# Zero-filling of the tail of the expert-output scratch in DRAM (`y_d`), and the semaphore counts that wait for it

A Trainium2 kernel in raw Bass, reviewed for correctness before it was run.

## The reference

~~~python
import math
import jax, jax.numpy as jnp
from jax import lax
import numpy as np
D_MODEL = 1024
BATCH = 1
SEQ = 512
DEPTH = 1
N_Q_HEADS = 16
N_KV_HEADS = 2
HEAD_DIM = 64
Q_GROUP = N_Q_HEADS // N_KV_HEADS
WINDOW = 128
BLOCK = 128
ATTN_W = N_Q_HEADS * HEAD_DIM
KV_W = N_KV_HEADS * HEAD_DIM
N_BUCKETS = 32
MAX_DISTANCE = 128
LRU_W = D_MODEL
LRU_BLOCKS = 8
LRU_BW = LRU_W // LRU_BLOCKS
CONV_W = 4
LRU_C = 8.0
N_EXPERTS = 16
N_GROUPS = 4
EXPERTS_PER_GROUP = N_EXPERTS // N_GROUPS
TOP_K = 2
EXPERT_FF = 512
ALPHA = (2 * DEPTH) ** 0.25
BETA = (8 * DEPTH) ** -0.25
LN_EPS = 1e-5
IN_SPLITS = (ATTN_W, KV_W, KV_W, LRU_W, LRU_W, D_MODEL, D_MODEL)
IN_W = sum(IN_SPLITS)
kernel_name = "hybrid_swa_rglru_grouped_moe_deepnorm_adaln"
def _layer_norm(x, g, b):
    xf = x.astype(jnp.float32)
    mu = xf.mean(-1, keepdims=True)
    var = jnp.square(xf - mu).mean(-1, keepdims=True)
    return ((xf - mu) * lax.rsqrt(var + LN_EPS) * g + b).astype(x.dtype)
def _t5_causal_bucket(dist):
    max_exact = N_BUCKETS // 2
    d = np.maximum(dist, 0)
    df = np.maximum(d, 1).astype(np.float32)
    large = max_exact + (np.log(df / max_exact) / math.log(MAX_DISTANCE / max_exact)
                         * (N_BUCKETS - max_exact)).astype(np.int32)
    large = np.minimum(large, N_BUCKETS - 1)
    return np.where(d < max_exact, d, large).astype(np.int32)
def _sliding_window_attention(q, k, v, rel_bias, sink):
    b, s, _ = q.shape
    nb = s // BLOCK
    q = q.reshape(b, nb, BLOCK, N_KV_HEADS, Q_GROUP, HEAD_DIM)
    def band(t):
        t = t.reshape(b, nb, BLOCK, N_KV_HEADS, HEAD_DIM)
        prev = jnp.pad(t[:, :-1], ((0, 0), (1, 0), (0, 0), (0, 0), (0, 0)))
        return jnp.concatenate([prev, t], axis=2)
    kb, vb = band(k), band(v)
    logits = jnp.einsum('bnqkgd,bnskd->bnkgqs', q, kb,
                        preferred_element_type=jnp.float32) * (HEAD_DIM ** -0.5)
    qi = np.arange(BLOCK)[:, None]
    sj = np.arange(2 * BLOCK)[None, :]
    dist = qi + BLOCK - sj
    in_window = (dist >= 0) & (dist < WINDOW)
    key_valid = (np.arange(nb)[:, None] * BLOCK - BLOCK + sj) >= 0
    mask = in_window[None] & key_valid[:, None, :]
    bias = rel_bias.astype(jnp.float32)[_t5_causal_bucket(dist)]
    bias = jnp.transpose(bias, (2, 0, 1)).reshape(N_KV_HEADS, Q_GROUP, BLOCK, 2 * BLOCK)
    logits = jnp.where(mask[None, :, None, None], logits + bias, -jnp.inf)
    sink_l = sink.astype(jnp.float32).reshape(N_KV_HEADS, Q_GROUP, 1, 1)
    m = jnp.maximum(logits.max(-1, keepdims=True), sink_l)
    p = jnp.exp(logits - m)
    probs = p / (p.sum(-1, keepdims=True) + jnp.exp(sink_l - m))
    out = jnp.einsum('bnkgqs,bnskd->bnqkgd', probs.astype(v.dtype), vb)
    return out.reshape(b, s, ATTN_W)
def _rg_lru(xb, conv_w, conv_b, wa, ba, wx, bx, lam):
    b, s, w = xb.shape
    xp = jnp.pad(xb, ((0, 0), (CONV_W - 1, 0), (0, 0)))
    xc = conv_b + sum(conv_w[j] * xp[:, j:j + s] for j in range(CONV_W))
    xh = xc.reshape(b, s, LRU_BLOCKS, LRU_BW)
    r = jax.nn.sigmoid(jnp.einsum('bshi,hij->bshj', xh, wa).reshape(b, s, w) + ba)
    i = jax.nn.sigmoid(jnp.einsum('bshi,hij->bshj', xh, wx).reshape(b, s, w) + bx)
    log_a = -LRU_C * r.astype(jnp.float32) * jax.nn.softplus(-lam.astype(jnp.float32))
    a = jnp.exp(log_a)
    inp = jnp.sqrt(-jnp.expm1(2.0 * log_a)) * (i * xc).astype(jnp.float32)
    def combine(lhs, rhs):
        a1, b1 = lhs
        a2, b2 = rhs
        return a1 * a2, a2 * b1 + b2
    _, h = lax.associative_scan(combine, (a, inp), axis=1)
    return h.astype(xb.dtype)
def _grouped_moe(u, router_w, router_b, w_gate, w_up, w_down):
    b, s, d = u.shape
    t = u.reshape(b * s, d)
    logits = jnp.dot(t, router_w, preferred_element_type=jnp.float32) + router_b.astype(jnp.float32)
    scores = jax.nn.softmax(logits, axis=-1)
    grouped = scores.reshape(-1, N_GROUPS, EXPERTS_PER_GROUP)
    group_score = lax.top_k(grouped, TOP_K)[0].sum(-1)
    g_sel = jnp.argmax(group_score, axis=-1)
    in_group = jnp.take_along_axis(grouped, g_sel[:, None, None], axis=1)[:, 0]
    w_top, i_top = lax.top_k(in_group, TOP_K)
    expert_idx = g_sel[:, None] * EXPERTS_PER_GROUP + i_top
    w_top = w_top / w_top.sum(-1, keepdims=True)
    combine = jnp.sum(jax.nn.one_hot(expert_idx, N_EXPERTS, dtype=jnp.float32)
                      * w_top[..., None], axis=1)
    h = jax.nn.silu(jnp.einsum('td,edf->tef', t, w_gate)) * jnp.einsum('td,edf->tef', t, w_up)
    h = h * combine[..., None].astype(h.dtype)
    out = jnp.einsum('tef,efd->td', h, w_down)
    return out.reshape(b, s, d)
def setup_inputs(seed: int = 0) -> dict:
    key = jax.random.key(seed)
    ks = jax.random.split(key, 24)
    def nrm(k, shape, scale):
        return jax.random.normal(k, shape, jnp.float32) * scale
    x = nrm(ks[0], (BATCH, SEQ, D_MODEL), 1.0)
    c = nrm(ks[1], (BATCH, D_MODEL), 1.0)
    ada_w = nrm(ks[2], (DEPTH, D_MODEL, 6 * D_MODEL), D_MODEL ** -0.5)
    ada_b = nrm(ks[3], (DEPTH, 6 * D_MODEL), 0.02)
    w_in = nrm(ks[4], (DEPTH, D_MODEL, IN_W), D_MODEL ** -0.5)
    v_lo = ATTN_W + KV_W
    w_in = w_in.at[:, :, v_lo:v_lo + KV_W].multiply(BETA)
    attn_sink = nrm(ks[5], (DEPTH, N_Q_HEADS), 0.5)
    rel_bias = nrm(ks[6], (N_BUCKETS, N_Q_HEADS), 0.5)
    conv_w = nrm(ks[7], (DEPTH, CONV_W, LRU_W), CONV_W ** -0.5)
    conv_b = nrm(ks[8], (DEPTH, LRU_W), 0.02)
    lru_wa = nrm(ks[9], (DEPTH, LRU_BLOCKS, LRU_BW, LRU_BW), LRU_BW ** -0.5)
    lru_ba = nrm(ks[10], (DEPTH, LRU_W), 0.02)
    lru_wx = nrm(ks[11], (DEPTH, LRU_BLOCKS, LRU_BW, LRU_BW), LRU_BW ** -0.5)
    lru_bx = nrm(ks[12], (DEPTH, LRU_W), 0.02)
    a_c = jax.random.uniform(ks[13], (DEPTH, LRU_W), jnp.float32, minval=0.9, maxval=0.999)
    a0 = a_c ** (1.0 / LRU_C)
    lru_lambda = jnp.log(a0) - jnp.log1p(-a0)
    w_out = nrm(ks[14], (DEPTH, D_MODEL, D_MODEL), D_MODEL ** -0.5 * BETA)
    ln1_g = 1.0 + nrm(ks[15], (DEPTH, D_MODEL), 0.02)
    ln1_b = nrm(ks[16], (DEPTH, D_MODEL), 0.02)
    router_w = nrm(ks[17], (D_MODEL, N_EXPERTS), D_MODEL ** -0.5)
    router_b = nrm(ks[18], (N_EXPERTS,), 0.01)
    moe_w_gate = nrm(ks[19], (DEPTH, N_EXPERTS, D_MODEL, EXPERT_FF), D_MODEL ** -0.5)
    moe_w_up = nrm(ks[20], (DEPTH, N_EXPERTS, D_MODEL, EXPERT_FF), D_MODEL ** -0.5)
    moe_w_down = nrm(ks[21], (DEPTH, N_EXPERTS, EXPERT_FF, D_MODEL), EXPERT_FF ** -0.5 * BETA)
    ln2_g = 1.0 + nrm(ks[22], (DEPTH, D_MODEL), 0.02)
    ln2_b = nrm(ks[23], (DEPTH, D_MODEL), 0.02)
    return {"x": x, "c": c, "ada_w": ada_w, "ada_b": ada_b, "w_in": w_in,
            "attn_sink": attn_sink, "rel_bias": rel_bias, "conv_w": conv_w, "conv_b": conv_b,
            "lru_wa": lru_wa, "lru_ba": lru_ba, "lru_wx": lru_wx, "lru_bx": lru_bx,
            "lru_lambda": lru_lambda, "w_out": w_out, "ln1_g": ln1_g, "ln1_b": ln1_b,
            "router_w": router_w, "router_b": router_b, "moe_w_gate": moe_w_gate,
            "moe_w_up": moe_w_up, "moe_w_down": moe_w_down, "ln2_g": ln2_g, "ln2_b": ln2_b}
def reference(x, c, ada_w, ada_b, w_in, attn_sink, rel_bias, conv_w, conv_b,
              lru_wa, lru_ba, lru_wx, lru_bx, lru_lambda, w_out, ln1_g, ln1_b,
              router_w, router_b, moe_w_gate, moe_w_up, moe_w_down, ln2_g, ln2_b):
    split_at = np.cumsum(IN_SPLITS)[:-1].tolist()
    c_act = jax.nn.silu(c)
    for l in range(DEPTH):
        mod = (c_act @ ada_w[l] + ada_b[l])[:, None, :]
        shift1, scale1, gate1, shift2, scale2, gate2 = jnp.split(mod, 6, axis=-1)
        u = x * (1.0 + scale1) + shift1
        q, k, v, lru_x, lru_gate, gate_a, gate_b = jnp.split(u @ w_in[l], split_at, axis=-1)
        y_a = _sliding_window_attention(q, k, v, rel_bias, attn_sink[l])
        y_b = _rg_lru(lru_x, conv_w[l], conv_b[l], lru_wa[l], lru_ba[l], lru_wx[l], lru_bx[l],
                      lru_lambda[l]) * jax.nn.gelu(lru_gate)
        y = jax.nn.sigmoid(gate_a) * y_a + jax.nn.sigmoid(gate_b) * y_b
        x = _layer_norm(ALPHA * x + gate1 * (y @ w_out[l]), ln1_g[l], ln1_b[l])
        u = x * (1.0 + scale2) + shift2
        f = _grouped_moe(u, router_w, router_b, moe_w_gate[l], moe_w_up[l], moe_w_down[l])
        x = _layer_norm(ALPHA * x + gate2 * f, ln2_g[l], ln2_b[l])
    return x
_drawn_inputs = setup_inputs
def setup_inputs(seed=0):
    import zlib
    import numpy as np
    out = dict(_drawn_inputs(seed))
    spreads = {}
    factors = {'attn_sink': 21.858,
     'lru_ba': 22.091,
     'lru_bx': 15.055,
     'ln2_g': 22.672,
     'ln2_b': 23.321,
     'router_b': 4.851,
     'rel_bias': 3.096}
    for name, (base, spread) in spreads.items():
        noise = np.random.default_rng([zlib.crc32(name.encode()), seed]).standard_normal(out[name].shape)
        drawn = base * np.exp(spread * noise) if base else spread * noise
        out[name] = __import__('jax').numpy.asarray(drawn.astype(out[name].dtype))
    for name, factor in factors.items():
        out[name] = (out[name] * factor).astype(out[name].dtype)
    return out
~~~

## The kernel before

This version passed the check below.

Parts that the change does not touch are left out, as marked.

~~~python
import math
from contextlib import ExitStack
import numpy as np
import concourse.bass as bass
from concourse import mybir
ALU = mybir.AluOpType
ACT = mybir.ActivationFunctionType
AX = mybir.AxisListType
F32 = mybir.dt.float32
F32R = mybir.dt.float32r
I32 = mybir.dt.int32
U32 = mybir.dt.uint32
P = 128
D = 1024
KT = D // P
T = 512
NT = T // P
NQ, HD = 16, 64
WIN = 128
NBUCKET, MAXDIST = 32, 128
NE, GRP, EPG = 16, 4, 4
FF = 512
FT = FF // P
ALPHA = 2 ** 0.25
EPS = 1e-5
LRU_C = 8.0
MASKED = -1e30
COL_Q, COL_K, COL_V, COL_LX = 0, 1024, 1152, 1280
COL_LG, COL_GA, COL_GB = 2304, 3328, 4352
TILES = ([("k", 0, COL_K), ("v", 0, COL_V)]
# ... lines 31 to 35 left out
NPROJ = len(TILES)
AT = {(kind, i): s for s, (kind, i, _) in enumerate(TILES)}
NSLOT = NPROJ + 1
SPLITS = ([[s + 2] for s in range(39)] + [[41, 42], [43, 44], [45, 46], [47, 48], [49]])
NU = 16
START = [13 + (3 * n) // 2 for n in range(NU)]
UNIT_AT = {s: n for n, s in enumerate(START)}
# ... lines 43 to 45 left out
SUB = 32
NOVER = 31
NBLK = NE + NOVER
TCOL = NBLK + 5
NSLOTS = 3
C_ID, C_LOW, C_HOT, C_TOK, C_EXP, C_LT, C_GT, C_COLG, C_SEL, C_END = 0, 128, 256, 640, 644, 660, 676, 692, 693, 709
C_IOTA, C_ROW, C_FLIP = C_END, C_END + 64, C_END + 64 + P
FIRST, MORE, LAST, NUM = 0, NE, 2 * NE, 3 * NE
def constants():
# ... lines 55 to 74 left out
    c[:, C_SEL:C_SEL + NE] = np.arange(P)[:, None] % 32 == np.arange(NE)[None]
    c[:, C_COLG] = np.arange(P) // SUB
    c[:, C_IOTA:C_IOTA + 64] = np.arange(64)
    c[:, C_FLIP:C_FLIP + P] = np.eye(P)[::-1]
    c[:, C_ROW:C_ROW + P] = np.arange(P) % SUB
    return c
def hybrid_layer(nc, x, c, ada_w, ada_b, w_in, attn_sink, rel_bias, conv_w, conv_b, lru_wa, lru_ba,
                 lru_wx, lru_bx, lru_lambda, w_out, ln1_g, ln1_b, router_w, router_b, moe_w_gate,
                 moe_w_up, moe_w_down, ln2_g, ln2_b, consts, out):
    def dram(name, shape, dt=F32):
        return nc.dram_tensor(name, shape, dt, kind="Internal").ap()
    bias_vec_d = dram("bias_vec_d", [NQ, 384])
    mod_d = dram("mod_d", [2, 4, 512])
    u2_d = dram("u2_d", [T, D])
    y_d = dram("y_d", [(NBLK + 4) * SUB, D])
    ctx = ExitStack()
    with ctx:
# ... lines 92 to 102 left out
        KB = 1024
        R_S = region(5 * KB + 768)
        R_A = region(16 * KB)
        R_B = region(16 * KB)
        R_W = region(36 * KB)
        R_Q = region(16 * KB)
        R_U = region(32 * KB)
        R_Y = region(16 * KB)
        R_Z = region(32 * KB)
        R_T = region(38 * KB)
# ... lines 113 to 202 left out
        ln1row, _ = at(R_T + 12 * KB, "ln1row", [P, 2, 512])
        zrow, _ = at(R_Z, "zrow", [P, D])
        woh, wol = [], []
        for k in range(KT):
# ... lines 207 to 267 left out
        xgs, o = at(o, "xgs", [P, 256])
        xs, o = at(o, "xs", [P, 2, 4, SUB])
        hsil, o = at(o, "hsil", [P, 256])
        h_sb, o = at(o, "h_sb", [P, 256])
        hT, o = at(o, "hT", [P, 2, 2, SUB])
        ysb = [at(R_W + 32 * KB + KB * i, f"ysb{i}", [P, 256])[0] for i in range(4)]
        gate2r, o = at(o, "gate2r", [P, D])
        g1r, o = at(o, "g1r", [P, D])
        b1r, o = at(o, "b1r", [P, D])
        assert o <= R_T + 38 * KB
        g2r, _ = at(R_A + 8 * KB, "g2r", [P, D])
        be2r, _ = at(R_A + 12 * KB, "be2r", [P, D])
        fsum = small("fsum", [P, NT, 3])
        fin = [[at(home + 4 * KB * i, f"fin{i}{j}", [P, D])[0] for j, home in enumerate((R_Q, R_U + 16 * KB, R_Y))]
               for i in range(NT)]
        psum = ctx.enter_context(nc.psum_tensor("psum", [P, 8, 512], F32))
        bank = [psum[:, i, :] for i in range(8)]
        scores = psum[:, 2:4, :].rearrange("p a (b s) -> p a b s", b=2)
        ptps = psum[:, 4:6, :].rearrange("p a (b h q) -> p a b h q", b=2, h=2)
        XB = (1, 2, 3, 5)
        def sem(name):
            return ctx.enter_context(nc.semaphore(name))
        const_in, param_in, small_in = (sem(n) for n in ("const_in", "param_in", "small_in"))
        x_in = [sem(f"x_in{c}") for c in range(2)]
        ada1_sem = [sem(f"ada1_in{j}") for j in range(8)]
        ada2_sem = [sem(f"ada2_in{j}") for j in range(A2_BUFS)]
        raw_in = [sem(f"raw_in{i}") for i in range(3)]
        gu_in = [[sem(f"gu_in{i}_{half}") for half in range(2)] for i in range(NSLOTS)]
        dn_in = [sem(f"dn_in{i}") for i in range(NSLOTS)]
        gath = [sem(f"gath{i}") for i in range(2)]
        iota_in = sem("iota_in")
        bias_dma, bias_in0, bias_in1, flip_in = sem("bias_dma"), sem("bias_in0"), sem("bias_in1"), sem("flip_in")
        late_in = sem("late_in")
        bias_in = [bias_in0, bias_in1]
        lruw_in, mod2_out, rows_in, x1_in = (sem(n) for n in ("lruw_in", "mod2_out", "rows_in", "x1_in"))
        ln1_in = sem("ln1_in")
        u2_st = [sem(f"u2_st{i}") for i in range(2)]
        y_st = [sem(f"y_st{i}") for i in range(4)]
        out_st = sem("out_st")
        fgather = [sem(f"fgather{i}") for i in range(NT)]
        names = """setup_done pcol_ps bvec_ps xT_ps u_even u_odd mod1_ps mod1_sb u_hi u_lo split_hi split_lo proj_ps evac
            pcol_sb exp_small dve_order c_done bvec_sb conv_done lr_ps li_ps er_done ti_done
            ix_done ta_done m2_done sqrt_done h_done sc_ps mod1_row logit_done exp_done pt_ps pt_sb o_ps pn_done
            ya_done sq_done g_arg g_tanh gelu_done yb_done y_done y_hi y_lo ada2_used
            mod2_raw mod2_row wout_ps ln_sqrt_in ln_sqrt x1_done u2_done u2T_ps u2T_sb part_ps part_sb logits_ps
            rt_exp_in rt_exp m_done pos_ps ctrl_done pool_went pe_went y_zero z_done idx_ready onehots idx_ps
            fin_a fin_z fin_s fin_sqrt xT_m_ps xgs_rdy xs_rdy gu_ps silu_done h_done_m
            hT_ps hT_sb d_ps y_ev fin_n fin_out v_ps v_sb idn_done pool_in t_done""".split()
        S = {n: sem(n) for n in names}
        block = ctx.enter_context(nc.Block())
        w_in_v = w_in[0].rearrange("(k p) n -> p k n", p=P)
        ada_v = ada_w[0].rearrange("(p j) n -> p j n", j=8)
        wg_v = moe_w_gate[0].rearrange("e (p k) f -> e p k f", p=P)
        wu_v = moe_w_up[0].rearrange("e (p k) f -> e p k f", p=P)
        wd_v = moe_w_down[0].rearrange("e (a p c) n -> e p a c n", p=P, c=2)
        u2_g = u2_d.rearrange("t (j n) -> (t j) n", j=4)
        y_v = y_d.rearrange("r (g n) -> g r n", g=4)
        def load_gate_up(sp, e, slot, half):
            ks = slice(4 * half, 4 * half + 4)
            for m, v in enumerate((wg_v, wu_v)):
                sp.dma_start(wgu[slot][m][:, ks, :], v[e][:, ks, :]).then_inc(gu_in[slot][half], 16)
        def load_down(sp, e, slot):
            for half in range(2):
                sp.dma_start(wdn[slot][:, 2 * half:2 * half + 2, :], wd_v[e][:, half, :, :]).then_inc(dn_in[slot], 16)
        @block.sync
        def _(sp):
            for j in range(8):
                sp.dma_start(ada1[:, j, :], ada_v[:, j, 0:2 * D]).then_inc(ada1_sem[j], 16)
            x_v = x[0].rearrange("(t p) n -> p t n", p=P)
            for q in range(2):
                sp.dma_start(x_sb[:, :, 512 * q:512 * q + 512], x_v[:, :, 512 * q:512 * q + 512]).then_inc(x_in[q], 16)
            def load_tile(t):
                if t >= 3:
                    sp.wait_ge(S["split_lo"], t - 2)
                if t < NPROJ:
                    col = TILES[t][2]
                    sp.dma_start(raw[t % 3][:, :].rearrange("p (k n) -> p k n", k=KT),
                                 w_in_v[:, :, col:col + P]).then_inc(raw_in[t % 3], 16)
                else:
                    k = t - NPROJ
                    sp.dma_start(raw[t % 3][:, :], w_out[0, k * P:(k + 1) * P, :]).then_inc(raw_in[t % 3], 16)
            for t in range(3):
                load_tile(t)
            sp.wait_ge(S["bvec_sb"], 1)
            sp.dma_start(bias_vec_d, bvec[:, :]).then_inc(bias_dma, 16)
            sp.wait_ge(bias_dma, 16)
            def load_bias(hg):
                if hg >= 2:
                    sp.wait_ge(S["logit_done"], 4 * (hg - 1))
                for par in range(2):
                    src = bass.AP(bias_vec_d.tensor, (4 * hg + par) * 384, [[1, P], [2 * 384, 2], [1, 256]])
                    sp.dma_start(bias[hg % 2][:, par, :, :], src).then_inc(bias_in[hg % 2], 16)
            sp.wait_ge(S["mod1_ps"], 8)
            sp.dma_start(wax[:, 0, :, :], lru_wa[0].rearrange("h i j -> i h j")).then_inc(lruw_in, 16)
            sp.dma_start(wax[:, 1, :, :], lru_wx[0].rearrange("h i j -> i h j")).then_inc(lruw_in, 16)
            for t in range(3, NPROJ + KT):
                load_tile(t)
                if t == 10:
                    load_bias(0)
                if t == START[4] - 3:
                    sp.wait_ge(S["mod2_row"], 2)
                    load_bias(1)
                if t == START[8] - 1:
                    load_bias(2)
                if t == START[12] - 1:
                    load_bias(3)
                if t == 17:
                    for h in range(2):
                        sp.wait_ge(S["mod2_row"], h + 1)
                        for g in range(4):
                            sp.dma_start(mod_d[h, g:g + 1, :], mod2row[32 * g:32 * g + 1, h, :]).then_inc(mod2_out, 16)
            sp.wait_ge(mod2_out, 16 * 8)
            mod_flat = mod_d.rearrange("h g n -> (h g n)")
            def row_of(i):
                return mod_flat[i * D:(i + 1) * D].partition_broadcast(P)
            sp.wait_ge(S["proj_ps"], NPROJ - 2)
            sp.dma_start(gate1r[:, :], row_of(0)).then_inc(rows_in, 16)
            sp.wait_ge(S["proj_ps"], NPROJ)
            for t in range(NT):
                sp.dma_start(x1[:, t, :], x[0, t * P:(t + 1) * P, :]).then_inc(x1_in, 16)
                if t == 0:
                    sp.dma_start(a2r[:, :], row_of(3)).then_inc(rows_in, 16)
                    sp.dma_start(b2r[:, :], row_of(1)).then_inc(rows_in, 16)
            sp.wait_ge(S["y_lo"], KT)
            load_gate_up(sp, 0, 0, 0)
            load_gate_up(sp, 0, 0, 1)
            load_down(sp, 0, 0)
            sp.wait_ge(S["wout_ps"], 2 * NT)
            sp.dma_start(iota[:, :], consts[:, C_IOTA:C_IOTA + 64 + P]).then_inc(iota_in, 16)
            sp.dma_start(gate2r[:, :], row_of(2)).then_inc(rows_in, 16)
            load_gate_up(sp, 1, 1, 0)
            load_gate_up(sp, 1, 1, 1)
            load_down(sp, 1, 1)
            sp.wait_ge(S["u2_done"], NT)
            for q in u2_st:
                sp.wait_ge(q, 16 * NT // 2)
            sp.wait_ge(S["logits_ps"], NT)
            sp.dma_start(g1r[:, :], ln1_g[0].partition_broadcast(P)).then_inc(ln1_in, 16)
            sp.dma_start(b1r[:, :], ln1_b[0].partition_broadcast(P)).then_inc(ln1_in, 16)
            load_gate_up(sp, 2, 2, 0)
            load_gate_up(sp, 2, 2, 1)
            load_down(sp, 2, 2)
            sp.wait_ge(S["ctrl_done"], 1)
            sp.wait_ge(S["idx_ps"], 1)
            sp.dma_start(g2r[:, :], ln2_g[0].partition_broadcast(P)).then_inc(rows_in, 16)
            sp.dma_start(be2r[:, :], ln2_b[0].partition_broadcast(P)).then_inc(rows_in, 16)
            def refill(e, slot, last):
                sp.wait_ge(S["gu_ps"], last + 1)
                load_gate_up(sp, e, slot, 0)
                load_gate_up(sp, e, slot, 1)
                sp.wait_ge(S["d_ps"], last + 1)
                load_down(sp, e, slot)
            with sp.Fori(1, 5) as trip:
                for slot in range(NSLOTS):
                    last = sp.value_load(ctrl[0:1, bass.ds(3 * trip + (LAST + slot - 3), 1)], min_val=0, max_val=NBLK - 1)
                    refill(3 * trip + slot, slot, last)
            last = sp.value_load(ctrl[0:1, LAST + 12:LAST + 13], min_val=0, max_val=NBLK - 1)
            refill(15, 0, last)
            for t in range(NT):
                sp.wait_ge(S["fin_out"], t + 1)
                sp.dma_start(out[0, t * P:(t + 1) * P, :], fin[t][0][:, :]).then_inc(out_st, 16)
            sp.wait_ge(out_st, 16 * NT)
        @block.gpsimd
        def _(pool):
            pool.dma_start(rbs[0:NBUCKET, :], rel_bias).then_inc(S["pool_in"], 16)
            pool.dma_start(sinkt[:, :], attn_sink[0].partition_broadcast(P)).then_inc(S["pool_in"], 16)
            pool.wait_ge(S["u_lo"], 1)
            pool.dma_start(flip[:, :], consts[:, C_FLIP:C_FLIP + P]).then_inc(flip_in, 16)
            for n in range(NA2):
                j, half = n // 2, n % 2
                if n == A2_BUFS:
                    for h in range(2):
                        for g in range(4):
                            lo_ = 2 * D + (4 * h + g) * 512
                            gg = (g + 2 * h) % 4
                            pool.dma_start(adab2[32 * gg:32 * gg + 32, h, :],
                                           ada_b[0, lo_:lo_ + 512].partition_broadcast(32)).then_inc(late_in, 16)
                    for h, v in enumerate((ln1_g, ln1_b)):
                        for g in range(2):
                            pool.dma_start(ln1row[64 + 32 * g:96 + 32 * g, h, :],
                                           v[0, g * 512:(g + 1) * 512].partition_broadcast(32)).then_inc(late_in, 16)
                    pool.dma_start(rw[:, :, 0:NE], router_w.rearrange("(p k) e -> p k e", p=P)).then_inc(late_in, 16)
                    pool.dma_start(rbr[:, :], router_b.rearrange("(a e) -> a e", a=1)).then_inc(late_in, 16)
                if n >= A2_BUFS:
                    pool.wait_ge(S["ada2_used"], n - A2_BUFS + 1)
                pool.dma_start(ada2[n % A2_BUFS][:, :], ada_v[:, j, (2 + 2 * half) * D:(4 + 2 * half) * D])\
                    .then_inc(ada2_sem[n % A2_BUFS], 16)
            pool.wait_ge(S["ada2_used"], NA2)
            pool.memset(zrow[:, :], 0.0).then_inc(S["z_done"], 1)
            pool.wait_ge(S["z_done"], 1)
            for n in range(7):
                pool.dma_start(y_d[(NE + 4 * n) * SUB:(NE + 4 * n) * SUB + P, :], zrow[:, :]).then_inc(S["y_zero"], 16)
            pool.dma_start(y_d[(NBLK - 3) * SUB:(NBLK + 1) * SUB, :], zrow[:, :]).then_inc(S["y_zero"], 16)
            pool.wait_ge(S["y_zero"], 16 * 8)
            for q in u2_st:
                pool.wait_ge(q, 16 * NT // 2)
            pool.wait_ge(S["idx_ready"], 1)
            def gather(par):
                pool.indirect_dma_start(xring[par][:, :], None, u2_g,
                                        bass.IndirectOffsetOnAxis(ap=idn[par][:, 0:1], axis=0)).then_inc(gath[par], 16)
            for par in range(2):
                pool.tensor_copy(idn[par][:, :], idx[:, par:par + 1]).then_inc(S["idn_done"], 1)
                pool.wait_ge(S["idn_done"], par + 1)
                gather(par)
            pool.wait_ge(S["ctrl_done"], 1)
            nblk = pool.value_load(ctrl[0:1, NUM:NUM + 1], min_val=NE, max_val=NBLK)
            with pool.Fori(0, nblk + 1, 2) as b:
                for par in range(2):
                    pool.wait_ge(gath[par], b * 8 + 16)
                    pool.wait_ge(S["xT_m_ps"], b + (par + 1))
                    pool.sem_inc(S["pool_went"], 1)
                    pool.tensor_copy(xgs[:, :], xring[par][:, :]).then_inc(S["xgs_rdy"], 1)
                    pool.tensor_copy(idn[par][:, :], idx[:, bass.ds(b + (par + 2), 1)]).then_inc(S["idn_done"], 1)
                    pool.wait_ge(S["xgs_rdy"], b + (par + 1))
                    pool.wait_ge(S["idn_done"], b + (par + 3))
                    pool.sem_inc(S["pool_went"], 1)
                    gather(par)
            for q in y_st:
                pool.wait_ge(q, ((nblk + 3) // 4) * 16 + 16)
            pool.sem_inc(S["pool_went"], 1)
            pool.wait_ge(S["x1_done"], NT)
            for t in range(NT):
                for r in range(2):
                    pool.indirect_dma_start(fin[t][1 + r][:, :], None, y_d,
                                            bass.IndirectOffsetOnAxis(ap=yrow[:, r, t:t + 1], axis=0)).then_inc(fgather[t], 16)
        @block.scalar
        def _(act):
            A = act.activation
            act.dma_start(ccol[:, :], c[0].rearrange("(p j) -> p j", j=8)).then_inc(small_in, 16)
            act.dma_start(cst[:, :], consts[:, 0:C_END]).then_inc(const_in, 16)
            for j, (a, b) in enumerate(((conv_w[0].rearrange("j (k p) -> (j k) p", p=P), 32),
                                        (conv_b[0].rearrange("(k p) -> k p", p=P), 8),
                                        (lru_ba[0].rearrange("(k p) -> k p", p=P), 8),
                                        (lru_bx[0].rearrange("(k p) -> k p", p=P), 8),
                                        (lru_lambda[0].rearrange("(k p) -> k p", p=P), 8))):
                r = (0, 32, 40, 48, 56)[j]
                act.dma_start(prm[r:r + b, :], a).then_inc(param_in, 16)
            for g in range(4):
                act.dma_start(adab1[32 * g:32 * g + 32, :], ada_b[0, g * 512:(g + 1) * 512].partition_broadcast(32))\
                    .then_inc(param_in, 16)
            act.wait_ge(small_in, 16)
            A(tiny[:, 0, :], ccol[:, :], ACT.Exp, scale=-1.0).then_inc(S["exp_small"], 1)
            act.wait_ge(S["pcol_ps"], 1)
            A(pcol[:, :], bank[7][:, 0:64], ACT.Copy).then_inc(S["pcol_sb"], 1)
            act.wait_ge(S["dve_order"], 2)
            A(tiny[:, 1, :], tiny[:, 1, :], ACT.Exp).then_inc(S["exp_small"], 1)
            act.wait_ge(S["bvec_ps"], 1)
            A(bvec[:, :], psum[0:16, 6, 0:384], ACT.Copy).then_inc(S["bvec_sb"], 1)
            def split(t):
                act.wait_ge(raw_in[t % 3], 16 * (t // 3 + 1))
                if t < NPROJ:
                    if t >= 3:
                        act.wait_ge(S["proj_ps"], t - 2)
                        act.wait_ge(S["split_lo"], t - 2)
                    A(whi[t % 3][:, :, :], raw[t % 3][:, :].rearrange("p (k n) -> p k n", k=KT), ACT.Copy)\
                        .then_inc(S["split_hi"], 1)
                else:
                    k = t - NPROJ
                    act.wait_ge(mod2_out, 16 * 8)
                    act.wait_ge(S["y_zero"], 16 * 8)
                    if k >= 4:
                        act.wait_ge(S["o_ps"], NU)
                        act.wait_ge(S["gelu_done"], KT)
                    A(woh[k][:, :], raw[t % 3][:, :], ACT.Copy).then_inc(S["split_hi"], 1)
            act.wait_ge(S["mod1_sb"], 2)
            for k in range(KT):
                bias_, scale_ = mod1[:, k:k + 1], mod1[:, 8 + k:9 + k]
                if k % 2 == 1:
                    act.wait_ge(S["u_odd"], k // 2 + 1)
                    A(uh[:, k, :], uT[:, k, :], ACT.Copy).then_inc(S["u_hi"], 1)
                else:
                    act.wait_ge(S["xT_ps"], k + 1)
                    A(uh[:, k, :], bank[XB[k % 4]], ACT.Identity, bias=bias_, scale=scale_).then_inc(S["u_hi"], 1)
                    A(uT[:, k, :], bank[XB[k % 4]], ACT.Identity, bias=bias_, scale=scale_).then_inc(S["u_even"], 1)
                if k == 1:
                    split(0)
            split(1)
            def evacuate(s):
                kind, i, _ = TILES[s]
                b = bank[s % 2]
                act.wait_ge(S["proj_ps"], s + 1)
                if kind == "k":
                    A(kk[1][:, :], b, ACT.Copy).then_inc(S["evac"], 1)
                elif kind == "v":
                    A(tt[0][:, :], b, ACT.Copy).then_inc(S["evac"], 1)
                elif kind == "lx":
                    if i >= 1:
                        act.wait_ge(S["conv_done"], i)
                    A(xpad[:, 3:3 + T], b, ACT.Copy).then_inc(S["evac"], 1)
                elif kind == "q":
                    A(q_sb[:, i, :], b, ACT.Copy, scale=HD ** -0.5).then_inc(S["evac"], 1)
                elif kind == "lg":
                    if i >= 2:
                        act.wait_ge(S["gelu_done"], i - 1)
                    A(gt[i % 2][:, :], b, ACT.Square).then_inc(S["sq_done"], 1)
                    A(xg[i % 2][:, :], b, ACT.Copy).then_inc(S["evac"], 1)
                elif kind == "gb":
                    act.wait_ge(S["gelu_done"], min(KT, KT - 1 + i))
                    if i >= 2:
                        act.wait_ge(S["yb_done"], i - 1)
                    A(gt[i % 2][:, :], b, ACT.Tanh, scale=0.5).then_inc(S["evac"], 1)
                else:
                    act.wait_ge(S["yb_done"], min(KT, KT - 1 + i))
                    if i >= 2:
                        act.wait_ge(S["y_done"], i - 1)
                    A(gt[i % 2][:, :], b, ACT.Tanh, scale=0.5).then_inc(S["evac"], 1)
            for s in range(NPROJ + 2):
                if 1 <= s <= NPROJ:
                    evacuate(s - 1)
                n = UNIT_AT.get(s - 3)
                if n is not None:
                    act.wait_ge(S["pt_ps"], n + 1)
                    if n >= 1:
                        act.wait_ge(S["o_ps"], n)
                    if n % 4 == 0:
                        A(ptb[:, :, :, 0, :], ptps[:, :, :, 0, :], ACT.Copy).then_inc(S["pt_sb"], 1)
                    else:
                        A(ptb[:, :, :, :, :], ptps[:, :, :, :, :], ACT.Copy).then_inc(S["pt_sb"], 1)
                i = s - 5
                if 0 <= i < KT:
                    act.wait_ge(S["lr_ps"], i + 1)
                    A(dec[:, i, :], bank[6], ACT.Sigmoid, bias=pcol[:, 40 + i:41 + i]).then_inc(S["er_done"], 1)
                for t in SPLITS[s]:
                    split(t)
                i = s - 5
                if 0 <= i < KT:
                    act.wait_ge(S["li_ps"], i + 1)
                    A(ix[:, i, :], bank[7], ACT.Sigmoid, bias=pcol[:, 48 + i:49 + i]).then_inc(S["ti_done"], 1)
                    act.wait_ge(S["er_done"], i + 1)
                    A(yb[:, i, :], dec[:, i, :], ACT.Tanh, scale=k8[:, i:i + 1]).then_inc(S["t_done"], 1)
                if s == 13:
                    act.wait_ge(S["t_done"], KT)
                    for i in range(KT):
                        A(dec[:, i, :], dec[:, i, :], ACT.Exp, scale=nk8[:, i:i + 1]).then_inc(S["ta_done"], 1)
                if s == 17:
                    act.wait_ge(S["m2_done"], KT)
                    A(yb[:, :, :], yb[:, :, :], ACT.Sqrt).then_inc(S["sqrt_done"], 1)
                if s in (6, 8):
                    h = 1 if s == 6 else 0
                    act.wait_ge(S["v_ps"], 5 - h)
                    A(kk[h][:, :], bank[4 + h], ACT.Copy).then_inc(S["v_sb"], 1)
                if s == 6:
                    act.wait_ge(S["v_ps"], 3)
                    A(vv[:, :, :], bank[4].rearrange("p (t n) -> p t n", t=NT), ACT.Copy).then_inc(S["v_sb"], 1)
                if s == 4:
                    act.wait_ge(S["v_ps"], 1)
                    A(kk[0][:, :], bank[4], ACT.Copy).then_inc(S["v_sb"], 1)
                    act.wait_ge(S["v_ps"], 2)
                    A(tt[0][:, :], bank[5], ACT.Copy).then_inc(S["v_sb"], 1)
                n = UNIT_AT.get(s - 4)
                if n is not None:
                    hg, blk_ = n // 4, n % 4
                    act.wait_ge(S["o_ps"], n + 1)
                    A(q_sb[:, 2 * hg:2 * hg + 2, blk_ * P:(blk_ + 1) * P],
                      bank[6][:, 0:256].rearrange("p (i q) -> p i q", i=2), ACT.Copy).then_inc(S["ya_done"], 1)
                i = s - (AT["lg", 0] + 1)
                if 0 <= i < KT:
                    act.wait_ge(S["g_arg"], i + 1)
                    A(gt[i % 2][:, :], gt[i % 2][:, :], ACT.Tanh, scale=math.sqrt(2 / math.pi)).then_inc(S["g_tanh"], 1)
                n = UNIT_AT.get(s - 1)
                if n is not None:
                    act.wait_ge(S["logit_done"], n + 1)
                    hi = P if n % 4 == 0 else 256
                    for a in range(2):
                        for b in range(2):
                            v = ssb[n % 2][:, a, b, 0:hi]
                            A(v, v, ACT.Exp, bias=negm[:, n % 4, 2 * a + b:2 * a + b + 1],
                              accum_out=rsum[:, n % 4, 2 * a + b:2 * a + b + 1]).then_inc(S["exp_done"], 1)
                    A(sm[:, n % 4, :], sm[:, n % 4, :], ACT.Exp).then_inc(S["exp_done"], 1)
                i = s - (AT["ga", 0] + 2)
                if 0 <= i < KT:
                    act.wait_ge(S["y_done"], i + 1)
                    A(yh[:, i, :], q_sb[:, i, :], ACT.Copy).then_inc(S["y_hi"], 1)
            def ln_sqrt(t):
                act.wait_ge(S["ln_sqrt_in"], t + 1)
                A(rstd[:, t:t + 1], aggr[:, t, 1:2], ACT.Sqrt, bias=epst[:, 0:1]).then_inc(S["ln_sqrt"], 1)
            def store_u2(t):
                act.wait_ge(S["u2_done"], t + 1)
                act.dma_start(u2_d[t * P:(t + 1) * P, :], u2[t % 2][:, :]).then_inc(u2_st[t % 2], 16)
            def u2_columns(t):
                if t >= 2:
                    act.wait_ge(S["part_ps"], t - 1)
                for half in range(2):
                    act.wait_ge(S["u2T_ps"], 2 * t + half + 1)
                    A(u2T[t % 2][:, 4 * half:4 * half + 4, :], bank[4 + half].rearrange("p (k n) -> p k n", k=4), ACT.Copy)\
                        .then_inc(S["u2T_sb"], 1)
            def logit_parts(t):
                act.wait_ge(S["part_ps"], t + 1)
                if t >= 1:
                    act.wait_ge(S["logits_ps"], t)
                A(lgT[:, :], bank[6][:, 128:256], ACT.Copy).then_inc(S["part_sb"], 1)
            ln_sqrt(0)
            store_u2(0)
            ln_sqrt(1)
            u2_columns(0)
            store_u2(1)
            logit_parts(0)
            u2_columns(1)
            ln_sqrt(2)
            store_u2(2)
            logit_parts(1)
            u2_columns(2)
            ln_sqrt(3)
            logit_parts(2)
            store_u2(3)
            u2_columns(3)
            logit_parts(3)
            act.wait_ge(S["rt_exp_in"], 1)
            A(sc[:, :, :], lg_[:, :, :], ACT.Exp).then_inc(S["rt_exp"], 1)
            act.sem_inc(S["y_ev"], 1)
            for q in y_st:
                act.sem_inc(q, 16)
            act.wait_ge(S["rt_exp"], 1)
            A(tiny[:, 0, :], tiny[:, 0, :], ACT.Silu).then_inc(S["rt_exp"], 1)
            def gated(b):
                act.wait_ge(S["gu_ps"], b + 1)
                A(hsil[64:128, :], psum[0:64, 0, 0:256], ACT.Silu).then_inc(S["silu_done"], 1)
            def x_columns(b):
                act.wait_ge(S["xT_m_ps"], b + 2)
                A(xs[:, :, :, :], bank[1][:, 0:256].rearrange("p (c j i) -> p c j i", c=2, j=4), ACT.Copy)\
                    .then_inc(S["xs_rdy"], 1)
            def y_out(b, q, stored):
                act.wait_ge(S["d_ps"], b + 1)
                act.wait_ge(y_st[q], stored)
                A(ysb[q][:, :], bank[3][:, 0:256], ACT.Copy).then_inc(S["y_ev"], 1)
                act.wait_ge(S["y_ev"], b + 2)
                act.dma_start(y_v[:, bass.ds(b * SUB, SUB), :], ysb[q][:, :]).then_inc(y_st[q], 16)
            x_columns(0)
            for b in range(4):
                gated(b)
                x_columns(b + 1)
                if b >= 1:
                    y_out(b - 1, b - 1, 16)
            act.wait_ge(S["ctrl_done"], 1)
            nblk = act.value_load(ctrl[0:1, NUM:NUM + 1], min_val=NE, max_val=NBLK)
            with act.Fori(4, nblk, 4) as b:
                for j in range(4):
                    gated(b + j)
                    x_columns(b + (j + 1))
                    if j == 0:
                        y_out(b - 1, 3, b * 4)
                    else:
                        y_out(b + (j - 1), j - 1, b * 4 + 16)
            quads = (nblk + 3) // 4
            y_out(quads * 4 - 1, 3, quads * 16)
# ... lines 713 to 731 left out
        def _(dve):
            V = nc.vector
# ... lines 734 to 999 left out
            dve.wait_ge(S["dve_order"], k_cnt)
            k_ovc = mark(V.tensor_scalar(cntq[:, :], cnt[:, :], 1.0 / SUB, None, ALU.mult))
            chain(V.tensor_tensor(t128[:, :, :, :], r2[:, :, :, :], pos[:, :, :].unsqueeze(1).to_broadcast(two), ALU.mult))
            dve.wait_ge(iota_in, 16)
# ... lines 1004 to 1010 left out
            dve.wait_ge(S["dve_order"], k_pr)
            k_wb = mark(V.tensor_scalar(prq[:, :, :], pr[:, :, :], 1.0 / SUB, None, ALU.mult))
            dve.wait_ge(S["dve_order"], k_ovc)
            k_ovi = mark(V.tensor_tensor_scan(ovi[:, :], ones[:, 0:NE], ovc[:, :], 0.0, ALU.mult, ALU.add))
# ... lines 1015 to 1026 left out
            dve.wait_ge(S["dve_order"], k_wb)
            k_pr = mark(V.scalar_tensor_tensor(pr[:, :, :], wb[:, :, :], -float(SUB), pr[:, :, :], ALU.mult, ALU.add))
            dve.wait_ge(S["dve_order"], k_first)
            k_fr = of_choice(fr[:, :, :], first.unsqueeze(1).unsqueeze(1).to_broadcast(two))
# ... lines 1031 to 1044 left out
            V.tensor_scalar(idx[:, :], bank[7][:, 128:128 + TCOL], 4.0, cst[:, C_COLG:C_COLG + 1], ALU.mult, ALU.add)\
                .then_inc(S["idx_ready"], 1)
            chain(V.tensor_scalar(yrf[:, :, :], fr[:, :, :], float(SUB), None, ALU.mult))
            chain(V.tensor_tensor(yrf[:, :, :], yrf[:, :, :], pr[:, :, :], ALU.add))
            chain(V.tensor_copy(yrow[:, :, :], yrf[:, :, :]))
# ... lines 1050 to 1065 left out
            for b in range(1, NT):
                h_columns(b - 1)
                settle(b)
                gate_times_up(b)
            nblk = dve.value_load(ctrl[0:1, NUM:NUM + 1], min_val=NE, max_val=NBLK)
            with dve.Fori(NT, nblk) as b:
                h_columns(b - 1)
# ... lines 1073 to 1095 left out
        def _(pe):
# ... lines 1097 to 1341 left out
            with pe.Fori(0, 5) as trip:
                for n, (slot, prev) in enumerate(((1, 0), (2, 1), (0, 2))):
                    first = pe.value_load(ctrl[0:1, bass.ds(3 * trip + (FIRST + n + 1), 1)], min_val=1, max_val=NBLK - 1)
                    more = pe.value_load(ctrl[0:1, bass.ds(3 * trip + (MORE + n + 1), 1)], min_val=0, max_val=NOVER)
                    landed = trip * 32 + (64 if slot == 0 else 32)
# ... lines 1347 to 1350 left out
                    more_blocks(first, more, slot, landed)
            nblk = pe.value_load(ctrl[0:1, NUM:NUM + 1], min_val=NE, max_val=NBLK)
            h_transpose(nblk - 1)
            down(nblk - 1, 0, 32 * 6)
# ... lines 1355 to 1357 left out
_INS = ["x", "c", "ada_w", "ada_b", "w_in", "attn_sink", "rel_bias", "conv_w", "conv_b", "lru_wa", "lru_ba",
        "lru_wx", "lru_bx", "lru_lambda", "w_out", "ln1_g", "ln1_b", "router_w", "router_b", "moe_w_gate",
        "moe_w_up", "moe_w_down", "ln2_g", "ln2_b"]
def kernel(**inputs):
# ... lines 1362 to 1365 left out
    for name in _INS + ["consts"]:
        a = constants() if name == "consts" else np.ascontiguousarray(inputs[name])
        arrays[f"in_{name}_dram"] = a
        args.append(nc.dram_tensor(f"in_{name}_dram", a.shape, mybir.dt.from_np(a.dtype), kind="ExternalInput").ap())
    out = nc.dram_tensor("out_0_dram", (1, T, D), F32, kind="ExternalOutput").ap()
# ... lines 1371 to 1374 left out
~~~

## The change

The kernel clears every overflow block of the DRAM scratch `y_d` before the expert blocks store into it and the final gather reads from it. The change extends the clearing from block 47 to the end of the tensor, so that the spare blocks also hold zeros. It issues one more 128-row DMA from `zrow` and raises the two `y_zero` waits from eight completions to nine.

~~~diff
--- before.py
+++ after.py
@@ -456,10 +456,11 @@
             pool.memset(zrow[:, :], 0.0).then_inc(S["z_done"], 1)
             pool.wait_ge(S["z_done"], 1)
             for n in range(7):
                 pool.dma_start(y_d[(NE + 4 * n) * SUB:(NE + 4 * n) * SUB + P, :], zrow[:, :]).then_inc(S["y_zero"], 16)
-            pool.dma_start(y_d[(NBLK - 3) * SUB:(NBLK + 1) * SUB, :], zrow[:, :]).then_inc(S["y_zero"], 16)
-            pool.wait_ge(S["y_zero"], 16 * 8)
+            for at_ in (NBLK - 3, NBLK):
+                pool.dma_start(y_d[at_ * SUB:(at_ + 4) * SUB, :], zrow[:, :]).then_inc(S["y_zero"], 16)
+            pool.wait_ge(S["y_zero"], 16 * 9)
             for q in u2_st:
                 pool.wait_ge(q, 16 * NT // 2)
             pool.wait_ge(S["idx_ready"], 1)
             def gather(par):
@@ -523,9 +524,9 @@
                         .then_inc(S["split_hi"], 1)
                 else:
                     k = t - NPROJ
                     act.wait_ge(mod2_out, 16 * 8)
-                    act.wait_ge(S["y_zero"], 16 * 8)
+                    act.wait_ge(S["y_zero"], 16 * 9)
                     if k >= 4:
                         act.wait_ge(S["o_ps"], NU)
                         act.wait_ge(S["gelu_done"], KT)
                     A(woh[k][:, :], raw[t % 3][:, :], ACT.Copy).then_inc(S["split_hi"], 1)
~~~

## The check

The check is the build for the chip, then a run in the instruction-level simulator with its race detector on. The run must end, and the outputs must be finite and agree with the reference within bounds. The ways it can end:

A. it passes
B. a data race: two accesses to the same memory (SBUF, PSUM or DRAM) that nothing orders, a PSUM bank conflict among them
C. a semaphore race: a wait that different increments can meet, or an increment or clear that is not ordered with a wait and can change what the wait sees
D. deadlock or hang: instructions wait on each other for ever, whether the build finds the cycle, the simulator stops, or the run times out
E. NaN or inf turns up in an output or on the way
F. wrong values: finite, but they differ from the reference by more than the check allows
G. a read of memory that was never written or still holds another tile's data, or an access out of bounds
H. the build refuses the kernel: no space, an operand or instruction that the hardware rules do not allow, or a check of the builder such as low-precision accumulation
I. the chip stops the program with an error

## The review, before the run

The edit touches the GpSimd zero-fill DMAs into `y_d`, their semaphore `y_zero`, and one ScalarE wait on it. The constants are NE = 16, NOVER = 31, NBLK = 47 and SUB = 32. `y_d` has (47 + 4) * 32 = 1632 rows, which is blocks 0 to 50.

**Bounds.** The first loop writes blocks 16+4n to 19+4n for n = 0..6, so blocks 16 to 43. The new loop has `at_` = 44, rows 1408 to 1535, and `at_` = 47, rows 1504 to 1631. The last row is 1631 of 1632, so nothing runs out of bounds. Each destination is [128, 1024] and matches `zrow`.

**Overlap of the two new DMAs.** `at_` = 44 covers blocks 44, 45, 46 and 47. `at_` = 47 covers blocks 47, 48, 49 and 50. Block 47, rows 1504 to 1535, is written by both. The start advances by three blocks while each transfer is four blocks long. Blocks 16 to 50 are 35 blocks, which nine four-block transfers cannot tile without an overlap. The old code ended at block 47 and its eight transfers were disjoint.

Nothing orders the two writes. They are issued back to back on the Pool queue, and the only wait is `pool.wait_ge(S["y_zero"], 16 * 9)`, after both. The Trainium skill, "DMA: Bandwidth & Descriptors", says that sharing an engine or queue does not order two DMAs, and that only waiting on the first one's completion semaphore does. The shared rows also come from different source partitions: 96 to 127 of `zrow` in the first DMA, 0 to 31 in the second. Both write 0.0, so the final bytes are the same. A race detector that compares address ranges and ordering, not values, still sees an unordered write after write in DRAM. It would miss this only if it treats DMAs of one queue as ordered.

**`y_zero` counts.** There are 7 + 2 = 9 DMAs of 16, or 144. Both visible waits ask for 16 * 9, the complete total, so no partial set of completions can satisfy them. A wait in the omitted VectorE or TensorE code still at 16 * 8 would be too weak, but none is shown.

**`zrow` lifetime.** The memset is followed by `pool.wait_ge(S["z_done"], 1)` before any DMA reads it. ScalarE waits for all nine completions before writing `woh`. This is the old protection with the count corrected.

**Zero-fill against expert stores.** `y_out` runs on ScalarE in program order after `act.wait_ge(S["y_zero"], 16 * 9)`. The largest stored block is quads * 4 - 1 = 47 for nblk = 47, so a real store into block 47 follows both zero-fills. Blocks 48 to 50 are never stored.

**Final gather.** The Pool queue waits for `y_zero`, then for every `y_st` at its final count, before gathering from `y_d`. The extra zeros cannot change a selected row.

**Deadlock.** The new DMA depends on nothing beyond what the earlier eight needed. The ScalarE wait at 144 is reached once all nine finish, and none of the nine waits on ScalarE's `woh` copies.

**Numerics and build.** No arithmetic, dtype or allocation changes. The transfers are ordinary fp32 SBUF-to-DRAM copies.

The least trusted place is `for at_ in (NBLK - 3, NBLK):` with its four-block slice. The doubt is whether the detector orders DMAs of one queue; by the chip's rules they are not ordered.

Chances: A 23%, B 71%, C 2%, D 1%, E 0.5%, F 0.5%, G 1%, H 0.5%, I 0.5%.

Forecast: B

## The result

The version failed with a data race.

~~~text
RaceCondition: Single-core race (core 0)
WRITE(y_d) without proper synchronization with prior op WRITE(y_d) that updates y_zero to 128, but this WRITE only waited on y_zero >= 0. Both are SDMA packets (numbered per (queue, engine) ring, over the whole run, in the order their producers registered them): prior is packets on SWDGE queue 0 (qPoolDynamic) engines 0,1,2,3,4,5,6,7,8,9,10,11,12,13,14,15 (#40 on engine 0); current is packets on SWDGE queue 0 (qPoolDynamic) engines 0,1,2,3,4,5,6,7,8,9,10,11,12,13,14,15 (#41 on engine 0): the two DMAs spray these bytes over their engines differently (or the simulator does not know which engine  [cut]
Prior Instruction I-614 :  PL DMACopy out=[dt.float32@y_d_set+1441792:[[1024, 128], [1, 1024]]] in=[dt.float32@zrow_124_set:[[1024, 128], [1, 1024]]] queue=qPoolDynamic mode=Copy oob_is_err=True cce_op=AluOpType.bypass single_packet=False ant_dge_precooked=False  update:S[y_zero]+=16
Current Instruction I-615 :  PL DMACopy out=[dt.float32@y_d_set+1540096:[[1024, 128], [1, 1024]]] in=[dt.float32@zrow_124_set:[[1024, 128], [1, 1024]]] queue=qPoolDynamic mode=Copy oob_is_err=True cce_op=AluOpType.bypass single_packet=False ant_dge_precooked=False  update:S[y_zero]+=16
~~~

## The repair

A later version passed the same check. Against the failing version:

~~~diff
--- before.py
+++ after.py
@@ -451,20 +451,20 @@
                 if n >= A2_BUFS:
                     pool.wait_ge(S["ada2_used"], n - A2_BUFS + 1)
                 pool.dma_start(ada2[n % A2_BUFS][:, :], ada_v[:, j, (2 + 2 * half) * D:(4 + 2 * half) * D])\
                     .then_inc(ada2_sem[n % A2_BUFS], 16)
             pool.wait_ge(S["ada2_used"], NA2)
             pool.memset(zrow[:, :], 0.0).then_inc(S["z_done"], 1)
             pool.wait_ge(S["z_done"], 1)
             for n in range(7):
                 pool.dma_start(y_d[(NE + 4 * n) * SUB:(NE + 4 * n) * SUB + P, :], zrow[:, :]).then_inc(S["y_zero"], 16)
-            for at_ in (NBLK - 3, NBLK):
-                pool.dma_start(y_d[at_ * SUB:(at_ + 4) * SUB, :], zrow[:, :]).then_inc(S["y_zero"], 16)
+            for b, n in ((NBLK - 3, 4), (NBLK + 1, 3)):
+                pool.dma_start(y_d[b * SUB:(b + n) * SUB, :], zrow[0:n * SUB, :]).then_inc(S["y_zero"], 16)
             pool.wait_ge(S["y_zero"], 16 * 9)
             for q in u2_st:
                 pool.wait_ge(q, 16 * NT // 2)
             pool.wait_ge(S["idx_ready"], 1)
             def gather(par):
                 pool.indirect_dma_start(xring[par][:, :], None, u2_g,
                                         bass.IndirectOffsetOnAxis(ap=idn[par][:, 0:1], axis=0)).then_inc(gath[par], 16)
             for par in range(2):
                 pool.tensor_copy(idn[par][:, :], idx[:, par:par + 1]).then_inc(S["idn_done"], 1)
~~~

## Why

The fault is in `for at_ in (NBLK - 3, NBLK):` with its body `y_d[at_ * SUB:(at_ + 4) * SUB, :]`. Each transfer covers four blocks, but the start advances by only three.

With NBLK = 47 and SUB = 32, the first pass writes blocks 44 to 47, rows 1408 to 1535. The second writes blocks 47 to 50, rows 1504 to 1631. Block 47, rows 1504 to 1535, is written by both.

The tool's message gives the same numbers. I-614 starts at element 1441792, which is 1408 * 1024, and I-615 at 1540096, which is 1504 * 1024. Both have the pattern `[[1024, 128], [1, 1024]]`, so each is 128 rows long. They start 96 rows apart and share 32 rows.

The semaphore figures fit as well. The seven earlier zero-fills raise `y_zero` to 112 and I-614 raises it to 128, the value in "updates y_zero to 128". Nothing before I-615 waits on that semaphore, hence "only waited on y_zero >= 0". The first wait, `pool.wait_ge(S["y_zero"], 16 * 9)`, stands after both DMAs and cannot order one before the other.

Both DMAs are on SWDGE queue 0 and use engines 0 to 15. The message says they "spray these bytes over their engines differently", or that the simulator does not know the engine. The source partitions suggest why: block 47 comes from `zrow` partitions 96 to 127 in the first DMA and from partitions 0 to 31 in the second. That the shared rows therefore land on different engines is an inference.

The version before had no such overlap. Its loop of seven ends at row 1408 and its last transfer ran from 1408 to 1536.

The repair replaces the starts and lengths with `for b, n in ((NBLK - 3, 4), (NBLK + 1, 3)):`. The first transfer is still rows 1408 to 1535. The second is now blocks 48 to 50, rows 1536 to 1631, read from `zrow[0:n * SUB, :]`, which is 96 partitions. The two are disjoint and together still reach the end of the 1632-row tensor.

This cures the race, because no row is written twice by the zero-fill. It does not rely on a wait or on any exemption in the detector.

The number of DMAs stays nine, so both waits at `16 * 9` remain correct and the repair leaves them alone. Neither those waits nor the loop of seven took part in the fault. A wait on `y_zero` at 128 between the two DMAs should also order them; that is not run.

The message is cut off, so it does not settle which of its two reasons applied, nor whether the detector would accept an overlap whose bytes ran on the same engines in both DMAs.

## On a chip

The overlap probably does no harm to the result on a chip: both DMAs write 0.0 to the shared rows, and every visible consumer waits until all nine have finished, so either order leaves the same bytes. This rests on the code; no run on a chip is shown. The ordering really is absent, since the DMA page of the Trainium skill says that one queue or engine does not order two DMAs, so different data in the two writes could leave either result or a mix of the two.

## The review in hindsight

The review was right, and the deciding step was to write out both row ranges: "Block 47, rows 1504 to 1535, is written by both." It then looked for a wait between the two DMAs, found only the one after them, and separated the harmless values from the missing order.

It left open whether the detector orders DMAs of one queue. It had already noted that the shared rows come "from different source partitions: 96 to 127 of `zrow` in the first DMA, 0 to 31 in the second", but did not go on to which engines carry those partitions. The descriptor swizzle in the skill puts partitions 96 to 127 on engines 8 to 15 and 0 to 31 on engines 0 to 7, for writes into a 128-partition SBUF tile. Applied to this store, that would have suggested that even ordering within each engine's ring does not cover the overlap.

## What to carry to other kernels

When a fill is extended with another fixed-size transfer, write out the first and last row of each one and check that the step equals the length. If the remainder is not a whole transfer, shorten the last one instead of moving its start back. Being on one queue does not order the writes of two DMAs, and here the race detector reported overlapping writes although both wrote the same constant. A wait for the total count after both does not order them against each other.
